# A change to a kernel

A Trainium2 kernel in Tile for eight cores. Each change is traced through the code before it is run; then its result is given, and at the end why.

## The reference

~~~python
import jax, jax.numpy as jnp
from jax import lax
import numpy as np
D_MODEL = 1024
BATCH = 1
SEQ = 1024
DEPTH = 1
D_A = D_MODEL
G_A = 8
GROUP_A = D_A // G_A
CHUNK_A = 128
H_B = 8
DK_B = D_MODEL // H_B
DV_B = D_MODEL // H_B
D_B = H_B * DK_B
CHUNK_B = 64
D_FF = 4 * D_MODEL
IN_WIDTHS = (D_A, D_A, D_B, D_B, D_B, D_B, D_MODEL, D_MODEL)
N_IN = 2 * D_A + 4 * D_B + 2 * D_MODEL
EPS = 1e-6
kernel_name = 'hybrid_sgu_hgrn2_block'
def rms_norm(x, g):
    xf = x.astype(jnp.float32)
    y = xf * lax.rsqrt(jnp.mean(xf * xf, axis=-1, keepdims=True) + EPS)
    return (y * g.astype(jnp.float32)).astype(x.dtype)
def layer_norm(x, g, b):
    xf = x.astype(jnp.float32)
    mu = jnp.mean(xf, axis=-1, keepdims=True)
    xc = xf - mu
    y = xc * lax.rsqrt(jnp.mean(xc * xc, axis=-1, keepdims=True) + EPS)
    return (y * g.astype(jnp.float32) + b.astype(jnp.float32)).astype(x.dtype)
def spatial_gating(u, v, ln_g, ln_b, w_s, b_s):
    B, S, _ = v.shape
    v = layer_norm(v, ln_g, ln_b)
    v = v.reshape(B, S // CHUNK_A, CHUNK_A, G_A, GROUP_A)
    causal = jnp.tril(jnp.ones((CHUNK_A, CHUNK_A), dtype=bool))
    w = jnp.where(causal[None], w_s, jnp.zeros_like(w_s))
    mixed = jnp.einsum('gts,bnsgc->bntgc', w, v) + jnp.transpose(b_s)[None, None, :, :, None]
    return u * mixed.reshape(B, S, D_A)
def hgrn2_chunk_step(state, inputs):
    qc, lfc, kc, vc = inputs
    bcum = jnp.cumsum(lfc, axis=-2)
    causal = jnp.tril(jnp.ones((CHUNK_B, CHUNK_B), dtype=bool))[:, :, None]
    diff = bcum[..., :, None, :] - bcum[..., None, :, :]
    decay = jnp.where(causal, jnp.exp(jnp.where(causal, diff, 0.0)), 0.0)
    scores = jnp.einsum('bhtk,bhsk,bhtsk->bhts', qc, kc, decay)
    o_intra = jnp.einsum('bhts,bhsv->bhtv', scores, vc)
    o_inter = jnp.einsum('bhtk,bhkv->bhtv', qc * jnp.exp(bcum), state)
    b_last = bcum[..., -1:, :]
    new_state = (jnp.exp(b_last[..., 0, :])[..., None] * state
                 + jnp.einsum('bhsk,bhsv->bhkv', kc * jnp.exp(b_last - bcum), vc))
    return new_state, o_intra + o_inter
def hgrn2_mix(q_raw, f_raw, i_raw, g_raw, lb, norm_g):
    B, S, _ = q_raw.shape
    nc = S // CHUNK_B
    q = jax.nn.silu(q_raw.astype(jnp.float32))
    lbf = lb.astype(jnp.float32)
    log_f = jnp.logaddexp(jnp.log(lbf), jnp.log1p(-lbf) + jax.nn.log_sigmoid(f_raw.astype(jnp.float32)))
    k = -jnp.expm1(log_f)
    v = i_raw.astype(jnp.float32)
    def to_chunks(t, dh):
        return t.reshape(B, nc, CHUNK_B, H_B, dh).transpose(1, 0, 3, 2, 4)
    xs = (to_chunks(q, DK_B), to_chunks(log_f, DK_B), to_chunks(k, DK_B), to_chunks(v, DV_B))
    s0 = jnp.zeros((B, H_B, DK_B, DV_B), jnp.float32)
    _, o = lax.scan(hgrn2_chunk_step, s0, xs)
    o = o.transpose(1, 0, 3, 2, 4).reshape(B, S, H_B, DV_B)
    gate = jax.nn.silu(g_raw.astype(jnp.float32)).reshape(B, S, H_B, DV_B)
    o = rms_norm(o, norm_g) * gate
    return o.reshape(B, S, D_B).astype(q_raw.dtype)
def setup_float32(seed: int = 0) -> dict:
    key = jax.random.key(0)
    ks = jax.random.split(key, 20)
    f32 = jnp.float32
    def nrm(k, shape, scale):
        return jax.random.normal(k, shape, f32) * scale
    return {
        'x': jax.random.normal(ks[0], (BATCH, SEQ, D_MODEL), f32),
        'mix_norm_g': 1.0 + nrm(ks[1], (DEPTH, D_MODEL), 0.02),
        'w_in': nrm(ks[2], (DEPTH, D_MODEL, N_IN), D_MODEL ** -0.5),
        'sgu_norm_g': 1.0 + nrm(ks[3], (DEPTH, D_A), 0.02),
        'sgu_norm_b': nrm(ks[4], (DEPTH, D_A), 0.02),
        'w_spatial': nrm(ks[5], (DEPTH, G_A, CHUNK_A, CHUNK_A), CHUNK_A ** -0.5),
        'b_spatial': 1.0 + nrm(ks[6], (DEPTH, G_A, CHUNK_A), 0.02),
        'lower_bounds': nrm(ks[7], (DEPTH, D_B), 0.1),
        'hgrn_norm_g': 1.0 + nrm(ks[8], (DEPTH, DV_B), 0.02),
        'w_branch_a': nrm(ks[9], (DEPTH, D_A, D_MODEL), D_A ** -0.5),
        'w_branch_b': nrm(ks[10], (DEPTH, D_B, D_MODEL), D_B ** -0.5),
        'w_out': nrm(ks[11], (DEPTH, D_MODEL, D_MODEL), D_MODEL ** -0.5),
        'mlp_norm_g': 1.0 + nrm(ks[12], (DEPTH, D_MODEL), 0.02),
        'w_mlp_up': nrm(ks[13], (DEPTH, D_MODEL, D_FF), D_MODEL ** -0.5),
        'w_mlp_down': nrm(ks[14], (DEPTH, D_FF, D_MODEL), D_FF ** -0.5),
        'final_norm_g': 1.0 + nrm(ks[15], (D_MODEL,), 0.02),
    }
def reference_float32(x, mix_norm_g, w_in, sgu_norm_g, sgu_norm_b, w_spatial, b_spatial, lower_bounds,
              hgrn_norm_g, w_branch_a, w_branch_b, w_out, mlp_norm_g, w_mlp_up, w_mlp_down,
              final_norm_g):
    lb_all = jnp.cumsum(jax.nn.softmax(lower_bounds.astype(jnp.float32), axis=0), axis=0)
    lb_all = lb_all - lb_all[0:1]
    for l in range(DEPTH):
        h = rms_norm(x, mix_norm_g[l])
        z = h @ w_in[l]
        parts = []
        start = 0
        for w in IN_WIDTHS:
            parts.append(z[..., start:start + w])
            start += w
        u, v, q_raw, f_raw, i_raw, g_raw, gate_a, gate_b = parts
        a = spatial_gating(jax.nn.gelu(u), jax.nn.gelu(v), sgu_norm_g[l], sgu_norm_b[l],
                           w_spatial[l], b_spatial[l])
        b = hgrn2_mix(q_raw, f_raw, i_raw, g_raw, lb_all[l], hgrn_norm_g[l])
        merged = (jax.nn.sigmoid(gate_a) * (a @ w_branch_a[l])
                  + jax.nn.sigmoid(gate_b) * (b @ w_branch_b[l]))
        x = x + merged @ w_out[l]
        h = rms_norm(x, mlp_norm_g[l])
        x = x + jnp.square(jax.nn.relu(h @ w_mlp_up[l])) @ w_mlp_down[l]
    return rms_norm(x, final_norm_g)
_first_inputs = setup_float32
def setup_float32(seed=0):
    import zlib
    import numpy as np
    out = dict(_first_inputs(seed))
    spreads = {}
    factors = {'mix_norm_g': 3.727,
     'sgu_norm_g': 52.606,
     'sgu_norm_b': 52.483,
     'b_spatial': 33.43,
     'hgrn_norm_g': 32.751,
     'mlp_norm_g': 15.075,
     'final_norm_g': 8.12}
    for name, (base, spread) in spreads.items():
        noise = np.random.default_rng([zlib.crc32(name.encode()), seed]).standard_normal(out[name].shape)
        drawn = base * np.exp(spread * noise) if base else spread * noise
        out[name] = __import__('jax').numpy.asarray(drawn.astype(out[name].dtype))
    for name, factor in factors.items():
        out[name] = (out[name] * factor).astype(out[name].dtype)
    return out
_narrow_inputs = setup_float32
def setup_float32(seed=0):
    out = dict(_narrow_inputs(seed))
    wider = {'sgu_norm_g': 4.99,
     'sgu_norm_b': 4.97,
     'b_spatial': 4.81,
     'hgrn_norm_g': 4.79,
     'final_norm_g': 3.18}
    for name, times in wider.items():
        mean = out[name].mean()
        out[name] = (mean + times * (out[name] - mean)).astype(out[name].dtype)
    return out
_drawn_inputs = setup_float32
def setup_float32(seed=0):
    import zlib
    import numpy as np
    out = dict(_drawn_inputs(seed))
    spreads = {}
    factors = {}
    for name, (base, spread) in spreads.items():
        noise = np.random.default_rng([zlib.crc32(name.encode()), seed]).standard_normal(out[name].shape)
        drawn = base * np.exp(spread * noise) if base else spread * noise
        out[name] = __import__('jax').numpy.asarray(drawn.astype(out[name].dtype))
    for name, factor in factors.items():
        out[name] = (out[name] * factor).astype(out[name].dtype)
    return out
def setup_inputs():
    return {k: jnp.asarray(v).astype(jnp.bfloat16) for k, v in setup_float32(0).items()}
def reference(**inputs):
    out = reference_float32(**{k: v.astype(jnp.float32) for k, v in inputs.items()})
    return jax.tree.map(lambda v: v.astype(jnp.bfloat16), out)
~~~

## The kernel

This version passes the check below. Parts that the changes do not touch are left out, as marked.

~~~python
import concourse.bass as bass
from concourse import mybir
from concourse.libnrt import PhysicalAddress, get_dma_mask_from_physical, logical_to_physical_core_id
from concourse.masks import make_identity
BF = mybir.dt.bfloat16
F32 = mybir.dt.float32
U16 = mybir.dt.uint16
AF = mybir.ActivationFunctionType
OP = mybir.AluOpType
AX = mybir.AxisListType
ET = mybir.EngineType
EPS = 1e-6
DT = 0.3
LOAD0, LOAD_DT = 17.0, 1.9
G8 = [list(range(8))]
def input_shard_spec():
    return {"w_mlp_up": (None, None, "hbm"), "w_mlp_down": (None, "hbm", None)}
def route(arm, to):
    me = arm.logical % 8
    dst = logical_to_physical_core_id(arm.logical - me + to, arm.node_id_4, trn_type="TRN2")
    mask = get_dma_mask_from_physical(arm.pa.phys, dst)
    pa = PhysicalAddress.from_phys(dst)
    return dict(pid=pa.pnc, routing_id=pa.rid, dma_engine_mask=mask), bin(mask).count("1")
def route_count(arm, src):
    frm = logical_to_physical_core_id(arm.logical - arm.logical % 8 + src, arm.node_id_4, trn_type="TRN2")
    return bin(get_dma_mask_from_physical(frm, arm.pa.phys)).count("1")
def kernel(tc, ins, outs):
# ... lines 28 to 34 left out
    ):
        def psum(shape, dt=F32, tag="z"):
            full = pp.tile([128, 512] if dt == F32 else [128, 1024], dt, name=tag, tag=tag, bufs={"z": 3, "ho": 1}.get(tag, 2))
            n = 1
            for d in shape[1:]:
                n *= d
            v = full[: shape[0], :n]
            if len(shape) == 3:
                v = v.rearrange("p (a b) -> p a b", a=shape[1])
            return v
        def big(name):
            return sb.tile([128, 8, 128], BF, name=name, tag="b2", bufs=17)
        def flat(v):
            return v.rearrange("p a b -> p (a b)")
        x = ins["x"][0]
        w_in = ins["w_in"][0]
        xall = wp.tile([128, 8, 1024], BF, name="xall", tag="wch")
        xt = [xall[:, i, :] for i in range(8)]
        xna = wp.tile([128, 8, 1024], BF, name="xna", tag="wch")
        hT = wp.tile([128, 8, 1024], BF, name="hT", tag="wch")
        wz = wp.tile([128, 8, 8, 128], BF, name="wz", tag="wch")
        U, V, Q, F, I, G, GA, GB = range(8)
        def load_wz(j):
            nc.sync.dma_start(
                out=wz[:, :, j, :],
                in_=w_in[:, bass.ds(pid * 128 + j * 1024, 128)].rearrange("(k p) c -> p k c", p=128),
            )
        def load_x(i):
            nc.sync.dma_start(out=xt[i], in_=x[i * 128 : (i + 1) * 128, :])
        vmix = sb.tile([8, 128], BF, name="vmix")
        vecs = sb.tile([9, 128], BF, name="vecs")
# ... lines 66 to 82 left out
        wsp = sb.tile([128, 128], BF, name="wsp")
        nc.sync.dma_start(out=wsp[:], in_=ins["w_spatial"][0][bass.ds(pid, 1)].rearrange("o t s -> (o t) s"))
        lng = sb.tile([128, 128], BF, name="lng")
        lnb = sb.tile([128, 128], BF, name="lnb")
        nc.sync.dma_start(out=lng[:], in_=ins["sgu_norm_g"][0:1, bass.ds(pid * 128, 128)].broadcast_to([128, 128]))
        nc.sync.dma_start(out=lnb[:], in_=ins["sgu_norm_b"][0:1, bass.ds(pid * 128, 128)].broadcast_to([128, 128]))
        bsr = sb.tile([128, 128], BF, name="bsr")
        nc.vector.memset(bsr[:], 0.0)
        nc.sync.dma_start(out=bsr[0:1, :], in_=ins["b_spatial"][0][bass.ds(pid, 1), :])
        xown = sb.tile([128, 1024], BF, name="xown", tag="b2", bufs=17)
        nc.sync.dma_start(out=xown[:], in_=x[bass.ds(pid * 128, 128), :])
        fng = sb.tile([128, 1024], BF, name="fng")
        def chunk(src, after=None):
            t = wp.tile([128, 8, 1024], BF, name="wch", tag="wch")
            if after is not None:
                nc.gpsimd.tensor_copy(t[:, :, 0:1], after)
            for k in range(0, 8, 2):
                load_piece(t, src, k)
            return t
        def load_piece(t, src, k):
            nc.sync.dma_start(out=t[:, k : k + 2, :], in_=src[k * 128 : (k + 2) * 128, :].rearrange("(k p) c -> p k c", p=128))
# ... lines 104 to 106 left out
        ident = sb.tile([128, 128], BF, name="ident")
        ones = sb.tile([128, 128], BF, name="ones")
        mhalf = sb.tile([128, 8], F32, name="mhalf")
        epsc = sb.tile([128, 1], F32, name="epsc")
        warm = sb.tile([128, 1], F32, name="warm")
        gcol = sb.tile([128, 17], F32, name="gcol")
        wspT = sb.tile([128, 128], BF, name="wspT")
        ss = sb.tile([128, 8], F32, name="ss")
        rs = sb.tile([128, 8], F32, name="rs")
        rsh = sb.tile([128, 2, 4], BF, name="rsh")
        rsB = sb.tile([128, 1024], F32, name="rsB", tag="f4", bufs=4)
        xTo = big("xTo")
        xTg = sb.tile([128, 8, 128], F32, name="xTg", tag="f4", bufs=4)
        qraw = sb.tile([128, 1024], BF, name="qraw", tag="b2", bufs=17)
        Qc = sb.tile([128, 1024], BF, name="Qc", tag="b2", bufs=17)
        Kc = sb.tile([128, 1024], BF, name="Kc", tag="b2", bufs=17)
        Ff = sb.tile([128, 1024], F32, name="Ff", tag="f4", bufs=4)
# ... lines 124 to 126 left out
        KT = big("KT")
        bT = sb.tile([128, 1024], BF, name="bT", tag="b2", bufs=17)
        oss = sb.tile([128, 8], F32, name="oss")
        ors = sb.tile([128, 8], F32, name="ors")
        vg = sb.tile([128, 8, 128], F32, name="vg", tag="f4", bufs=4)
        st = sb.tile([128, 8, 6], F32, name="st")
        sta = sb.tile([128, 8, 48], F32, name="sta")
        mv = sb.tile([128, 8, 2], F32, name="mv")
        va = sb.tile([128, 8], F32, name="va")
        nb = sb.tile([128, 8], F32, name="nb")
        uT = sb.tile([128, 1024], BF, name="uT", tag="b2", bufs=17)
        vh = big("vh")
        aT = sb.tile([128, 1024], BF, name="aT", tag="b2", bufs=17)
        gt = sb.tile([128, 2, 1024], BF, name="gt")
        ao, bo, gao, gbo = big("ao"), big("bo"), big("gao"), big("gbo")
        masks = [sb.tile([128, 64 >> l], BF, name=f"mask{l}") for l in range(6)]
        xg_in = sb.tile([128, 8, 128], BF, name="xg_in")
        part_in = sb.tile([128, 8, 128], BF, name="part_in")
        ev = sb.tile([128, 8, 1024], BF, name="ev")
        live = {}
        events = []
        def at(t):
            def put(fn):
                events.append((t, len(events), fn))
                return fn
            return put
        @at(0.0)
        def _():
            nc.vector.memset(ones[:], 1.0)
            make_identity(nc, ident[:])
            nc.vector.memset(mhalf[:], -0.5)
            nc.vector.memset(epsc[:], EPS)
            nc.scalar.activation(warm[:], epsc[:], AF.Sqrt)
        for r, t in enumerate((2.1, 2.2, 2.3, 7.6, 7.7, 7.8, 9.0, 9.1)):
            at(t)(lambda r=r: nc.gpsimd.memset(ev[:, r, :], 0.0))
        @at(0.5)
        def _():
            busy(20)
        def busy(n):
            wps = psum([128, 128])
            for _ in range(n):
                nc.tensor.matmul(wps, lhsT=ones[:], rhs=ones[:], start=True, stop=True)
        for t, n in ((6.3, 12),):
            at(t)(lambda n=n: busy(n))
        @at(2.0)
        def _():
            for l in range(6):
                h = 1 << l
                nc.vector.tensor_reduce(masks[l][:], ident[:].rearrange("p (n two h) -> p n two h", two=2, h=h)[:, :, 0, :], axis=AX.X, op=OP.max)
        def gains(src, lo, hi):
            vt = psum([128, hi - lo], BF, "ho")
            nc.tensor.transpose(vt, src[:], ident[0 : hi - lo, 0 : hi - lo])
            (nc.scalar.copy if lo else nc.vector.tensor_copy)(gcol[:, lo:hi], vt)
        at(5.0)(lambda: gains(vmix, 0, 8))
        at(25.7)(lambda: gains(vecs, 8, 17))
        @at(25.0)
        def _():
            nc.gpsimd.affine_select(wsp[:], wsp[:], pattern=[[-1, 128]], compare_op=OP.is_ge, fill=0.0, base=0, channel_multiplier=1)
        @at(26.6)
        def _():
            wt_ps = psum([128, 128], BF, "ho")
            nc.tensor.transpose(wt_ps, wsp[:], ident[:])
            nc.scalar.copy(wspT[:], wt_ps)
        def square(t, on_act):
            junk = rot.tile([128, 1024], BF, name="junk", tag="junk")
            if on_act:
                nc.scalar.activation(junk[:], xt[t], AF.Square, accum_out=ss[:, t : t + 1])
            else:
                nc.vector.scalar_tensor_tensor(junk[:], xt[t], 1.0, xt[t], op0=OP.mult, op1=OP.mult, accum_out=ss[:, t : t + 1])
        ss3 = sb.tile([128, 2], F32, name="ss3")
        def square3():
            junk = rot.tile([128, 1024], BF, name="junk", tag="junk")
            nc.vector.scalar_tensor_tensor(junk[:, :512], xt[3][:, :512], 1.0, xt[3][:, :512], op0=OP.mult, op1=OP.mult, accum_out=ss3[:, 0:1])
            nc.vector.tensor_scalar(ss3[:, 0:1], ss3[:, 0:1], 1.0 / 1024, EPS, op0=OP.mult, op1=OP.add)
        def rstd_first():
            nc.scalar.activation(rs[:, 0:3], ss[:, 0:3], AF.Sqrt, scale=1.0 / 1024, bias=epsc[:])
            junk = rot.tile([128, 1024], BF, name="junk", tag="junk")
            nc.scalar.activation(junk[:, 512:], xt[3][:, 512:], AF.Square, accum_out=ss3[:, 1:2])
            nc.scalar.activation(rs[:, 3:4], ss3[:, 1:2], AF.Sqrt, scale=1.0 / 1024, bias=ss3[:, 0:1])
        def recip_first():
            nc.vector.reciprocal(rs[:, 0:4], rs[:, 0:4])
            nc.vector.tensor_copy(rsh[:, 0, :], rs[:, 0:4])
            nc.vector.tensor_tensor(rsh[:, 1, :], rs[:, 0:4], rsh[:, 0, :], op=OP.subtract)
        def spread_first():
            pr = psum([128, 4, 128], tag="ho")
            for t in range(4):
                for i in range(2):
                    nc.tensor.matmul(pr[:, t, :], lhsT=rsh[:, i, t : t + 1].broadcast_to([128, 128]), rhs=ident[:], start=(i == 0), stop=(i == 1))
            nc.vector.tensor_copy(rsB[:, :512], flat(pr))
        def scaled(key):
            zn = rot.tile([128, 512], F32, name="zn", tag="t2", bufs=3)
            nc.vector.tensor_tensor(zn[:], live[key], rsB[:, :512], op=OP.mult)
            live[key] = zn[:]
        def rstd(t):
            nc.gpsimd.tensor_scalar(rs[:, t : t + 2], ss[:, t : t + 2], 1.0 / 1024, EPS, op0=OP.mult, op1=OP.add)
            nc.gpsimd.tensor_tensor(rs[:, t : t + 2], rs[:, t : t + 2], mhalf[:, 0:2], op=OP.pow)
        def scale_x(t):
            nc.vector.tensor_scalar(xna[:, t, :], xt[t], rs[:, t : t + 1], None, op0=OP.mult)
        def flip(t, tags):
            hf, i = divmod(t, 4)
            src = xna if hf else xall
            if i == 0:
                live[f"pt{hf}"] = [psum([128, 2, 512], BF, g) for g in tags]
            for k in range(8):
                nc.tensor.transpose(live[f"pt{hf}"][k // 2][:, k % 2, i * 128 : (i + 1) * 128], src[:, t, k * 128 : (k + 1) * 128], ident[:])
        def unflip(hf, k):
            src = live[f"pt{hf}"][k // 2][:, k % 2, :]
            o = hT[:, k, hf * 512 : hf * 512 + 512]
            if k in ((3, 6, 7), (2, 3, 6, 7))[hf]:
                nc.scalar.activation(o, src, AF.Copy, scale=gcol[:, k : k + 1])
            else:
                nc.vector.tensor_scalar(o, src, gcol[:, k : k + 1], None, op0=OP.mult)
        plan = [
            (3.2, square, 0, True), (3.9, square, 1, False), (4.7, square, 2, True), (5.55, square3),
            (5.9, rstd_first), (7.35, recip_first), (7.9, spread_first),
            (3.2, flip, 0, ("h0", "h0", "h1", "h1")), (4.0, flip, 1, ()), (4.8, flip, 2, ()), (5.6, flip, 3, ()),
            (9.4, square, 4, True), (10.9, square, 5, True), (13.7, square, 6, False), (14.7, square, 7, True),
            (12.0, rstd, 4), (14.2, scale_x, 4), (15.3, scale_x, 5), (15.85, rstd, 6), (16.9, scale_x, 6), (17.2, scale_x, 7),
            (15.6, flip, 4, ("h0", "h1", "h1", "ho")), (16.1, flip, 5, ()), (17.85, flip, 6, ()), (18.4, flip, 7, ()),
        ]
        for t, fn, *args in plan:
            at(t)(lambda fn=fn, args=args: fn(*args))
        for k in range(8):
            at((6.1, 6.5, 6.9, 6.8, 7.4, 7.8, 7.4, 7.8)[k])(lambda k=k: unflip(0, k))
            at((19.0, 19.1, 18.95, 19.5, 19.9, 20.3, 20.1, 20.6)[k])(lambda k=k: unflip(1, k))
        at(8.2)(lambda: nc.scalar.activation(warm[:], epsc[:], AF.Sigmoid))
        def early_chunk(n, src):
            for q in range(4):
                @at(LOAD0 + LOAD_DT * (4 * n + q))
                def _(q=q):
                    if q == 0:
                        live["w", n] = wp.tile([128, 8, 1024], BF, name="wch", tag="wch")
                    t = live["w", n]
                    nc.gpsimd.memset(t[:, 2 * q : 2 * q + 2, 0:1], 0.0)
                    load_piece(t, src, 2 * q)
        for n, src in enumerate((ins["w_branch_a"][0], ins["w_branch_b"][0], ins["w_out"][0], w_up[0])):
            early_chunk(n, src)
        def zcol(j, hf, t0, dt=0.29):
            key = ("z", j, hf)
            def mm(k):
                if k == 0:
                    live[key] = psum([128, 512])
                nc.tensor.matmul(live[key], lhsT=wz[:, k, j, :], rhs=hT[:, k, hf * 512 : hf * 512 + 512], start=(k == 0), stop=(k == 7))
            for k in range(8):
                at(t0 + dt * k)(lambda k=k: mm(k))
        def zrow(j, hf, t0, dt=0.29, tiles=range(4)):
            key = ("z", j, hf)
            def mm(i, k2):
                if i == 0 and k2 == 0:
                    live[key] = psum([128, 4, 128])
                t = hf * 4 + i
                for k in range(k2, k2 + 4):
                    nc.tensor.matmul(live[key][:, i, :], lhsT=hT[:, k, t * 128 : (t + 1) * 128], rhs=wz[:, k, j, :], start=(k == 0), stop=(k == 7))
            for i in tiles:
                for k2 in (0, 4):
                    at(t0 + dt * (2 * (i - tiles[0]) + k2 // 4))(lambda i=i, k2=k2: mm(i, k2))
        def half(hf):
            return slice(hf * 512, hf * 512 + 512), slice(hf * 4, hf * 4 + 4)
        def q_in(hf, t0):
            hs, _ = half(hf)
            if hf == 0:
                at(t0)(lambda: scaled(("z", Q, 0)))
                t0 += 0.6
            @at(t0)
            def _():
                z = live["z", Q, hf]
                sq = rot.tile([128, 512], F32, name="sq", tag="t2", bufs=3)
                nc.scalar.activation(sq[:], z, AF.Sigmoid)
                live["sq", hf] = sq
            @at(t0 + 0.5)
            def _():
                nc.vector.tensor_tensor(qraw[:, hs], live["z", Q, hf], live["sq", hf][:], op=OP.mult)
        def f_in(hf, t0, wait, t_pd):
            hs, _ = half(hf)
            if hf == 0:
                at(t0)(lambda: scaled(("z", F, 0)))
                t0 += 0.6
            @at(t0)
            def _():
                nc.scalar.activation(Ff[:, hs], live["z", F, hf], AF.Sigmoid)
                nc.scalar.activation(Kc[:, hs], live["z", F, hf], AF.Sigmoid, scale=-1.0)
            @at(t0 + wait)
            def _():
                nc.vector.tensor_tensor(Qc[:, hs], qraw[:, hs], Ff[:, hs], op=OP.mult)
            @at(t_pd)
            def _():
                pd = psum([128, 4, 128], tag=f"h{hf}")
                for c in range(4):
                    o = hf * 512 + c * 128
                    nc.tensor.matmul(pd[:, c, :], lhsT=Kc[:, o : o + 128], rhs=qraw[:, o : o + 128], start=True, stop=True)
                live["pd", hf] = pd
            @at(t_pd + 0.4)
            def _():
                _, cs = half(hf)
                nc.vector.tensor_tensor(Pm[:, cs, :], live["pd", hf], ident[:].unsqueeze(1).broadcast_to([128, 4, 128]), op=OP.mult)
            live["tot", hf] = Ff[:, hs]
        def level(hf, l, t0):
            hs, cs = half(hf)
            h = 1 << l
            nb = 64 // h
            n2 = 4 * nb
            Qv = Qc[:, hs].rearrange("p (n two h) -> p n two h", two=2, h=h)
            Kv = Kc[:, hs].rearrange("p (n two h) -> p n two h", two=2, h=h)
            @at(t0)
            def _():
                pl = psum([128, 4, 64], tag=f"h{hf}")
                for c in range(4):
                    o = hf * 512 + c * 128
                    nc.tensor.matmul(
                        pl[:, c, :].rearrange("p (n h) -> p n h", h=h),
                        lhsT=Kc[:, o : o + 128],
                        rhs=Qv[:, c * nb : (c + 1) * nb, 1, :],
                        start=True,
                        stop=True,
                    )
                live["pl", hf] = pl
            @at(t0 + 0.25)
            def _():
                tv = live["tot", hf].rearrange("p (n two) -> p n two", two=2)
                nc.gpsimd.tensor_tensor(Kv[:, :, 0, :], Kv[:, :, 0, :], tv[:, :, 1:2].broadcast_to([128, n2, h]), op=OP.mult)
                nc.vector.tensor_tensor(Qv[:, :, 1, :], Qv[:, :, 1, :], tv[:, :, 0:1].broadcast_to([128, n2, h]), op=OP.mult)
            @at(t0 + 0.55)
            def _():
                pl = live["pl", hf]
                if l < 6:
                    nc.vector.copy_predicated(
                        Pm[:, cs, :].rearrange("p c (n two h) -> p c n two h", two=2, h=h)[:, :, :, 1, :],
                        masks[l][:].bitcast(U16).unsqueeze(1).unsqueeze(3).broadcast_to([128, 4, nb, h]),
                        pl.rearrange("p c (n h) -> p c n h", h=h),
                    )
                else:
                    nc.scalar.copy(Pm[0:64, cs, 64:128], pl[0:64])
            @at(t0 + 0.9)
            def _():
                tv = live["tot", hf].rearrange("p (n two) -> p n two", two=2)
                nt = rot.tile([128, n2], F32, name=f"tot{l}", tag=f"tot{l}")
                nc.vector.tensor_tensor(nt[:].unsqueeze(2), tv[:, :, 0:1], tv[:, :, 1:2], op=OP.mult)
                live["tot", hf] = nt[:]
        def keys_out(hf, t0):
            _, cs = half(hf)
            @at(t0)
            def _():
                pk = psum([128, 4, 128], BF, f"h{hf}")
                for c in range(4):
                    o = hf * 512 + c * 128
                    nc.tensor.transpose(pk[:, c, :], Kc[:, o : o + 128], ident[:])
                live["pk", hf] = pk
            @at(t0 + 0.4)
            def _():
                nc.scalar.copy(KT[:, cs, :], live["pk", hf])
            @at(t0 + 1.0)
            def _():
                pu = psum([128, 4, 128], tag=f"h{hf}")
                for c in range(4):
                    nc.tensor.matmul(pu[:, c, :], lhsT=KT[:, hf * 4 + c, :], rhs=Vv[:, hf * 4 + c, :], start=True, stop=True)
                live["pu", hf] = pu
        def chain(hf, t0, dt=0.75, pv=0.0):
            @at(t0 + pv)
            def _():
                live["po", hf] = psum([128, 4, 128], tag="ho")
                for c in range(4):
                    cc = hf * 4 + c
                    nc.tensor.matmul(live["po", hf][:, c, :], lhsT=Pm[:, cc, :], rhs=Vv[:, cc, :], start=(c == 0), stop=False)
            def carry(c):
                cc = hf * 4 + c
                S, pu = live.get("S"), live["pu", hf]
                S2 = rot.tile([128, 128], F32, name="S", tag="S")
                if S is None:
                    nc.vector.tensor_copy(S2[:], pu[:, c, :])
                else:
                    nc.vector.scalar_tensor_tensor(S2[:], S[:], live["tot", hf][:, c : c + 1], pu[:, c, :], op0=OP.mult, op1=OP.add)
                live["S"] = S2
                live["Sb", cc] = rot.tile([128, 128], BF, name="Sb", tag="Sb", bufs=4)
                (nc.scalar.copy if hf else nc.gpsimd.tensor_copy)(live["Sb", cc][:], S2[:])
            def read(c):
                cc = hf * 4 + c
                nc.tensor.matmul(live["po", hf][:, c, :], lhsT=Qc[:, cc * 128 : cc * 128 + 128], rhs=live["Sb", cc - 1][:], start=False, stop=(c == 3))
            for c in range(4):
                if hf * 4 + c < 7:
                    at(t0 + dt * c)(lambda c=c: carry(c))
                if hf * 4 + c > 0:
                    at(t0 + max(dt * c + 0.3, pv + 0.01 * c))(lambda c=c: read(c))
        def heads_out(hf, t0, wait):
            hs, cs = half(hf)
            @at(t0)
            def _():
                for c in range(4):
                    cc = hf * 4 + c
                    junk2 = rot.tile([128, 128], F32, name="junk2", tag="junk2")
                    nc.scalar.activation(junk2[:], live["po", hf][:, c, :], AF.Square, accum_out=oss[:, cc : cc + 1])
            @at(t0 + wait)
            def _():
                nc.gpsimd.tensor_scalar(ors[:, cs], oss[:, cs], 1.0 / 128, EPS, op0=OP.mult, op1=OP.add)
                nc.gpsimd.tensor_tensor(ors[:, cs], ors[:, cs], mhalf[:, 0:4], op=OP.pow)
                if hf == 0:
                    nc.gpsimd.tensor_tensor(ors[:, cs], ors[:, cs], rs[:, 0:4], op=OP.mult)
        def heads_gate(hf, t0, wait=1.1):
            hs, cs = half(hf)
            @at(t0)
            def _():
                bm = rot.tile([128, 4, 128], BF, name="bm", tag="bm")
                for c in range(4):
                    cc = hf * 4 + c
                    nc.vector.scalar_tensor_tensor(bm[:, c, :], live["po", hf][:, c, :], ors[:, cc : cc + 1], sg[:, cc, :], op0=OP.mult, op1=OP.mult)
                live["bm", hf] = bm
            @at(t0 + wait)
            def _():
                pb = psum([128, 4, 128], BF, f"h{hf}")
                for c in range(4):
                    nc.tensor.transpose(pb[:, c, :], live["bm", hf][:, c, :], ident[:])
                live["pb", hf] = pb
            @at(t0 + wait + 0.5)
            def _():
                nc.scalar.activation(bT[:, hs], flat(live["pb", hf]), AF.Copy, scale=gcol[:, 16:17])
        def i_out(hf, t0):
            _, cs = half(hf)
            at(t0)(lambda: rows(hf, Vv, live["z", I, hf], AF.Copy))
        def rows(hf, out, z, fn):
            if hf:
                nc.scalar.activation(out[:, 4:8, :], z, fn)
            else:
                for i in range(4):
                    nc.scalar.activation(out[:, i, :], z[:, i, :], fn, scale=rs[:, i : i + 1])
        def g_out(hf, t0):
            _, cs = half(hf)
            @at(t0)
            def _():
                sgm = rot.tile([128, 4, 128], F32, name="sgm", tag="t2", bufs=3)
                if hf:
                    nc.scalar.activation(sgm[:], live["z", G, hf], AF.Sigmoid)
                else:
                    rows(0, sgm, live["z", G, 0], AF.Sigmoid)
                live["sgm", hf] = sgm
            @at(t0 + (0.6 if hf else 1.5))
            def _():
                nc.vector.tensor_tensor(sg[:, cs, :], live["z", G, hf], live["sgm", hf][:], op=OP.mult)
        def v_out(hf, t0):
            _, cs = half(hf)
            at(t0)(lambda: rows(hf, vg, live["z", V, hf], AF.Gelu_apprx_tanh))
            for i in range(4):
                at(t0 + (1.2 if hf == 0 else 0.6) + 0.2 * i)(lambda i=i: nc.vector.bn_stats(st[:, hf * 4 + i, :], vg[:, hf * 4 + i, :]))
        def v_stats(t0):
            @at(t0)
            def _():
                c_ = live["cc"]
                r = c_.sems[0]
                inc = c_.remote_dma_broadcast_einops(sta[:], st[:].rearrange("p a b -> p (a b)"), remote_sem=r, repeat="R p f -> S p R f")
                c_.wait_inc(r, inc, acquire=[sta[:]])
            for hf in range(2):
                @at(t0 + 5.3 + 0.5 * hf)
                def _(cs=half(hf)[1]):
                    for t in range(cs.start, cs.stop):
                        nc.vector.bn_aggr(mv[:, t, :], sta[:, :, t * 6 : t * 6 + 6])
                    nc.vector.tensor_scalar(va[:, cs], mv[:, cs, 1], EPS, None, op0=OP.add)
                    nc.gpsimd.tensor_tensor(va[:, cs], va[:, cs], mhalf[:, 0:4], op=OP.pow)
                    nc.gpsimd.tensor_tensor(nb[:, cs], mv[:, cs, 0], va[:, cs], op=OP.mult)
                    nc.gpsimd.tensor_scalar(nb[:, cs], nb[:, cs], -1.0, 0.0, op0=OP.mult, op1=OP.add)
        def u_out(hf, t0):
            hs, _ = half(hf)
            if hf == 0:
                at(t0)(lambda: scaled(("z", U, 0)))
                t0 += 0.6
            at(t0)(lambda: nc.scalar.activation(uT[:, hs], live["z", U, hf], AF.Gelu_apprx_tanh))
        def v_mix(t0):
            for hf in range(2):
                hs, cs = half(hf)
                @at(t0 + 1.5 * hf)
                def _(hf=hf, cs=cs):
                    for t in range(hf * 4, hf * 4 + 4):
                        nc.scalar.activation(vh[:, t, :], vg[:, t, :], AF.Identity, scale=va[:, t : t + 1], bias=nb[:, t : t + 1])
                @at(t0 + 1.2 + 1.5 * hf)
                def _(hf=hf, cs=cs):
                    nc.vector.tensor_tensor(vh[:, cs, :], vh[:, cs, :], lng[:].unsqueeze(1).broadcast_to([128, 4, 128]), op=OP.mult)
                    nc.vector.tensor_tensor(vh[:, cs, :], vh[:, cs, :], lnb[:].unsqueeze(1).broadcast_to([128, 4, 128]), op=OP.add)
                @at(t0 + 2.6 + 1.5 * hf)
                def _(hf=hf):
                    pm = psum([128, 4, 128], tag=f"h{hf}")
                    for i in range(4):
                        t = hf * 4 + i
                        nc.tensor.matmul(pm[:, i, :], lhsT=vh[:, t, :], rhs=wspT[:], start=True, stop=False)
                        nc.tensor.matmul(pm[:, i, :], lhsT=ones[:], rhs=bsr[:], start=False, stop=True)
                    live["pm", hf] = pm
                @at(t0 + 3.6 + 1.5 * hf)
                def _(hf=hf, hs=hs):
                    nc.vector.tensor_tensor(aT[:, hs], flat(live["pm", hf]), uT[:, hs], op=OP.mult)
        def gate_out(j, hf, t0):
            hs, _ = half(hf)
            if hf == 0:
                at(t0)(lambda: scaled(("z", GA + j, 0)))
                t0 += 0.6
            at(t0)(lambda: nc.scalar.activation(gt[:, j, hs], live["z", GA + j, hf], AF.Sigmoid))
        def a2a(dst, src, n, t0):
            @at(t0)
            def _():
                c_ = live["cc"]
                r = c_.sems[n]
                inc = c_.remote_dma_broadcast_einops(dst, src, remote_sem=r, rearrange="R p (S t) -> S p R t")
                c_.wait_inc(r, inc, acquire=[dst])
        def own_x(t0):
            for b in range(2):
                @at(t0 + 0.8 * b)
                def _(b=b):
                    pt = psum([128, 4, 128], BF, "h1")
                    for k in range(4):
                        nc.tensor.transpose(pt[:, k, :], xown[:, (b * 4 + k) * 128 : (b * 4 + k + 1) * 128], ident[:])
                    nc.scalar.copy(xTo[:, b * 4 : b * 4 + 4, :], pt)
                    for k in range(b * 4, b * 4 + 4):
                        nc.gpsimd.tensor_scalar(xTg[:, k, :], xTo[:, k, :], gcol[:, 8 + k : 9 + k], 0.0, op0=OP.mult, op1=OP.add)
        zcol(Q, 0, 7.1, 0.27)
        q_in(0, 9.6)
        zcol(F, 0, 10.0, 0.263)
        f_in(0, 12.2, 0.5, 14.9)
        zrow(I, 0, 12.15, 0.263)
        i_out(0, 15.85)
        zrow(G, 0, 14.25, 0.263, range(0, 2))
        zrow(G, 0, 16.65, 0.263, range(2, 4))
        for l, t in enumerate((16.3, 17.7, 19.2, 20.7, 22.1, 23.4, 24.7)):
            level(0, l, t)
        g_out(0, 17.8)
        zrow(V, 0, 18.9, 0.27)
        at(21.2)(lambda: nc.scalar.activation(warm[:], epsc[:], AF.Gelu_apprx_tanh))
        v_out(0, 21.3)
        zrow(V, 1, 21.2, DT)
        v_out(1, 23.6)
        at(24.2)(lambda: nc.scalar.activation(warm[:], epsc[:], AF.Sigmoid))
        v_stats(25.2)
        zcol(Q, 1, 23.6, DT)
        q_in(1, 26.1)
        keys_out(0, 26.0)
        chain(0, 27.2)
        zcol(F, 1, 26.1, DT)
        f_in(1, 28.6, 0.6, 29.8)
        at(29.7)(lambda: nc.scalar.activation(warm[:], epsc[:], AF.Gelu_apprx_tanh))
        heads_out(0, 31.2, 1.0)
        zcol(U, 0, 28.6, DT)
        u_out(0, 31.2)
        for l in range(7):
            level(1, l, 31.0 + 1.35 * l)
        zcol(U, 1, 31.1, DT)
        u_out(1, 33.6)
        at(34.2)(lambda: nc.scalar.activation(warm[:], epsc[:], AF.Sigmoid))
        heads_gate(0, 34.3, 1.6)
        v_mix(34.5)
        a2a(ao[:], aT[:], 2, 39.8)
        zrow(I, 1, 33.6, 0.31)
        i_out(1, 36.2)
        zrow(G, 1, 36.1, 0.31)
        g_out(1, 38.7)
        keys_out(1, 40.8)
        chain(1, 42.0, pv=0.8)
        heads_out(1, 45.0, 0.5)
        heads_gate(1, 46.7, 1.6)
        zcol(GA, 0, 38.6, 0.31)
        gate_out(0, 0, 41.1)
        zcol(GA, 1, 41.2, 0.31)
        gate_out(0, 1, 43.7)
        a2a(gao[:], gt[:, 0, :], 3, 44.3)
        zcol(GB, 0, 43.7, 0.31)
        gate_out(1, 0, 46.2)
        zcol(GB, 1, 46.2, 0.31)
        gate_out(1, 1, 48.7)
        a2a(bo[:], bT[:], 1, 48.9)
        a2a(gbo[:], gt[:, 1, :], 4, 49.3)
        own_x(48.75)
        cc = tc.collective(
            replica_groups=G8,
            shared_outs=[t[:] for t in (sta, bo, ao, gao, gbo, xg_in, part_in, ev)],
            sems=13,
        )
        with cc as c_:
            live["cc"] = c_
            with tc.manual_schedule(engines={ET.PE, ET.DVE, ET.Activation, ET.Pool}):
                for _, _, fn in sorted(events, key=lambda e: e[:2]):
                    fn()
            wa, wb, wo, wu0 = (live["w", n] for n in range(4))
            wu = [wu0, chunk(w_up[1], gbo[:, :, 0:1])]
            def branch(w, act, tags=("z", "z"), halves=False):
                res = [psum([128, 4, 128], tag=g) for g in tags]
                for ks in (range(4), range(4, 8)) if halves else (range(8),):
                    for b in range(2):
                        for m in range(4):
                            n = b * 4 + m
                            for k in ks:
                                nc.tensor.matmul(res[b][:, m, :], lhsT=w[:, k, n * 128 : (n + 1) * 128], rhs=act[:, k, :], start=(k == 0 and (m == 0 or not halves)), stop=(k == 7 and (m == 3 or not halves)))
                return res
            ma = sb.tile([128, 8, 128], F32, name="ma", tag="f4", bufs=4)
            for b, p in enumerate(branch(wa, ao)):
                nc.vector.tensor_tensor(ma[:, b * 4 : b * 4 + 4, :], p, gao[:, b * 4 : b * 4 + 4, :], op=OP.mult)
            mt = big("mt")
            pB = branch(wb, bo, ("h1", "z"))
            for b in range(2):
                for m in range(0, 4, 2):
                    n = b * 4 + m
                    mb = rot.tile([128, 2, 128], F32, name="mb", tag="mb", bufs=2)
                    nc.vector.tensor_tensor(mb[:], pB[b][:, m : m + 2, :], gbo[:, n : n + 2, :], op=OP.mult)
                    nc.vector.tensor_tensor(mt[:, n : n + 2, :], mb[:], ma[:, n : n + 2, :], op=OP.add)
            x2g = sb.tile([128, 8, 128], BF, name="x2g", tag="b2", bufs=17)
            x2T = sb.tile([128, 8, 128], BF, name="x2T", tag="b2", bufs=17)
            for b, p in enumerate(branch(wo, mt, halves=True)):
                for m in range(4):
                    n = b * 4 + m
                    nc.vector.scalar_tensor_tensor(x2g[:, n, :], p[:, m, :], gcol[:, 8 + n : 9 + n], xTg[:, n, :], op0=OP.mult, op1=OP.add)
                nc.vector.tensor_tensor(x2T[:, b * 4 : b * 4 + 4, :], p, xTo[:, b * 4 : b * 4 + 4, :], op=OP.add)
            for arm in tc.SwitchCoreId([ET.Pool], n=128):
                kw, n_eng = route(arm, (arm.logical % 8) ^ 1)
# ... lines 632 to 635 left out
            for who, act in enumerate((x2g, xg_in)):
                hid = sb.tile([128, 16, 128], BF, name=f"hid{who}")
                hids.append(hid)
                for j in range(2):
                    for b, p in enumerate(branch(wu[j], act, halves=(who == 0 and j == 0))):
                        rl = rot.tile([128, 4, 128], F32, name="rl", tag="t2", bufs=3)
# ... lines 642 to 645 left out
            for h in range(2):
# ... lines 647 to 649 left out
                x2 = sb.tile([64, 1024], F32, name=f"x2{h}", tag="f4", bufs=4)
                nc.vector.tensor_copy(x2[:], flat(px))
                s2 = sb.tile([64, 1], F32, name=f"s2{h}")
                r2 = sb.tile([64, 1], F32, name=f"r2{h}")
                junk3 = rot.tile([64, 1024], BF, name="junk", tag="junk")
                nc.scalar.activation(junk3[:], x2[:], AF.Square, accum_out=s2[:])
                nc.vector.tensor_scalar(s2[:], s2[:], 1.0 / 1024, EPS, op0=OP.mult, op1=OP.add)
                nc.vector.reciprocal(r2[:], s2[:])
                x2s.append(x2)
                r2s.append(r2)
            nc.scalar.activation(warm[:64], r2s[1][:], AF.Sqrt)
            def down(hid, t0, n, q, between=None):
                p = psum([128, 2, n])
                for m in range(2):
                    o = (2 * q + m) * 128
                    for k in range(16):
                        if m == 1 and k == 10 and between is not None:
                            between()
                        nc.tensor.matmul(p[:, m, :], lhsT=wd[k // 8][:, k % 8, o : o + 128], rhs=hid[:, k, t0 : t0 + n], start=(k == 0), stop=(k == 15))
                return p
# ... lines 670 to 681 left out
            for h in range(2):
                x2, r2 = x2s[h], r2s[h]
                x3 = sb.tile([64, 1024], F32, name=f"x3{h}", tag="f4", bufs=4)
                x3g = sb.tile([64, 1024], F32, name=f"x3g{h}", tag="f4", bufs=4)
                s3 = sb.tile([64, 4], F32, name=f"s3{h}")
                sp = sb.tile([64, 1], F32, name=f"sp{h}")
                r3 = sb.tile([64, 1], F32, name=f"r3{h}")
                of = sb.tile([64, 1024], BF, name=f"of{h}", tag="b2", bufs=17)
                live["x3", h] = (x2, r2, x3, x3g, s3, sp, r3, of)
            def finish(h, q):
# ... lines 692 to 697 left out
                junk4 = rot.tile([64, 256], BF, name="junk4", tag="junk4")
# ... lines 699 to 729 left out
            with tc.manual_schedule(engines={ET.PE}):
                last = None
                for h in range(2):
                    for q in range(4):
                        p = down(hids[0], h * 64, 64, q, None if last is None else lambda: finish(*last))
                        dn = rot.tile([128, 2, 64], BF, name="dn", tag="dn")
# ... lines 736 to 740 left out
~~~

## The check

Each version is built for the chip and then run in the instruction-level simulator with its race detector on. The run must end, and the outputs must be finite and agree with the reference within bounds. A version can fail by a data race, a semaphore race, a deadlock, NaN or inf, wrong values, a read of memory that it has not written, or a refusal by the build. The simulator fills memory that was never written with NaN and refuses most reads of bytes that still belong to an earlier tile. Tile gives a tile its slot at its first write; tiles of one tag take their slots in the order in which the code first writes them, while other ready work may be reordered; a deadlock over slots is found when the kernel is built. The race detector takes semaphore waits and drains, with what follows from them, as order. Queue order serves between TensorE's matmuls and transposes, except in the row-tile case below; on another engine it does not order a compute instruction's write after an earlier compute instruction's read, whatever the distance. It also counts as data races, when nothing orders them, two engines on one PSUM bank and 32-partition quadrant, reads included; two matmuls from different row tiles of one tiling mode into one bank and quadrant; and two Pool instructions in which different Q7 cores both read or both write the same 16 partitions, the cores being counted from each operand's start partition. A wait on an engine's compute instruction covers its earlier compute instructions. Most reads of SBUF or PSUM bytes last written under another tensor's name are refused, padding included.

## Change 1, to the kernel above

~~~diff
--- before.py
+++ after.py
@@ -178,11 +178,11 @@
             nc.tensor.transpose(vt, src[:], ident[0 : hi - lo, 0 : hi - lo])
             (nc.scalar.copy if lo else nc.vector.tensor_copy)(gcol[:, lo:hi], vt)
         at(5.0)(lambda: gains(vmix, 0, 8))
-        at(25.7)(lambda: gains(vecs, 8, 17))
-        @at(25.0)
+        at(23.9)(lambda: gains(vecs, 8, 17))
+        @at(23.8)
         def _():
             nc.gpsimd.affine_select(wsp[:], wsp[:], pattern=[[-1, 128]], compare_op=OP.is_ge, fill=0.0, base=0, channel_multiplier=1)
-        @at(26.6)
+        @at(25.5)
         def _():
             wt_ps = psum([128, 128], BF, "ho")
             nc.tensor.transpose(wt_ps, wsp[:], ident[:])
@@ -197,11 +197,13 @@
         def square3():
             junk = rot.tile([128, 1024], BF, name="junk", tag="junk")
             nc.vector.scalar_tensor_tensor(junk[:, :512], xt[3][:, :512], 1.0, xt[3][:, :512], op0=OP.mult, op1=OP.mult, accum_out=ss3[:, 0:1])
+        def mean3():
             nc.vector.tensor_scalar(ss3[:, 0:1], ss3[:, 0:1], 1.0 / 1024, EPS, op0=OP.mult, op1=OP.add)
         def rstd_first():
             nc.scalar.activation(rs[:, 0:3], ss[:, 0:3], AF.Sqrt, scale=1.0 / 1024, bias=epsc[:])
             junk = rot.tile([128, 1024], BF, name="junk", tag="junk")
             nc.scalar.activation(junk[:, 512:], xt[3][:, 512:], AF.Square, accum_out=ss3[:, 1:2])
+        def rstd3():
             nc.scalar.activation(rs[:, 3:4], ss3[:, 1:2], AF.Sqrt, scale=1.0 / 1024, bias=ss3[:, 0:1])
         def recip_first():
             nc.vector.reciprocal(rs[:, 0:4], rs[:, 0:4])
@@ -237,18 +239,18 @@
             else:
                 nc.vector.tensor_scalar(o, src, gcol[:, k : k + 1], None, op0=OP.mult)
         plan = [
-            (3.2, square, 0, True), (3.9, square, 1, False), (4.7, square, 2, True), (5.55, square3),
-            (5.9, rstd_first), (7.35, recip_first), (7.9, spread_first),
+            (3.2, square, 0, True), (3.9, square, 1, False), (4.7, square, 2, True), (5.55, square3), (6.45, mean3),
+            (5.9, rstd_first), (6.6, rstd3), (7.35, recip_first), (7.9, spread_first),
             (3.2, flip, 0, ("h0", "h0", "h1", "h1")), (4.0, flip, 1, ()), (4.8, flip, 2, ()), (5.6, flip, 3, ()),
-            (9.4, square, 4, True), (10.9, square, 5, True), (13.7, square, 6, False), (14.7, square, 7, True),
-            (12.0, rstd, 4), (14.2, scale_x, 4), (15.3, scale_x, 5), (15.85, rstd, 6), (16.9, scale_x, 6), (17.2, scale_x, 7),
-            (15.6, flip, 4, ("h0", "h1", "h1", "ho")), (16.1, flip, 5, ()), (17.85, flip, 6, ()), (18.4, flip, 7, ()),
+            (9.4, square, 4, True), (10.9, square, 5, True), (15.4, square, 6, False), (14.7, square, 7, True),
+            (12.0, rstd, 4), (13.85, scale_x, 4), (14.6, scale_x, 5), (16.6, rstd, 6), (17.5, scale_x, 6), (17.6, scale_x, 7),
+            (15.3, flip, 4, ("h0", "h1", "h1", "ho")), (15.8, flip, 5, ()), (18.7, flip, 6, ()), (19.2, flip, 7, ()),
         ]
         for t, fn, *args in plan:
             at(t)(lambda fn=fn, args=args: fn(*args))
         for k in range(8):
             at((6.1, 6.5, 6.9, 6.8, 7.4, 7.8, 7.4, 7.8)[k])(lambda k=k: unflip(0, k))
-            at((19.0, 19.1, 18.95, 19.5, 19.9, 20.3, 20.1, 20.6)[k])(lambda k=k: unflip(1, k))
+            at((19.8, 20.0, 20.0, 20.3, 20.5, 21.3, 21.0, 21.5)[k])(lambda k=k: unflip(1, k))
         at(8.2)(lambda: nc.scalar.activation(warm[:], epsc[:], AF.Sigmoid))
         def early_chunk(n, src):
             for q in range(4):
@@ -473,14 +475,15 @@
                 inc = c_.remote_dma_broadcast_einops(sta[:], st[:].rearrange("p a b -> p (a b)"), remote_sem=r, repeat="R p f -> S p R f")
                 c_.wait_inc(r, inc, acquire=[sta[:]])
             for hf in range(2):
-                @at(t0 + 5.3 + 0.5 * hf)
+                @at(t0 + 5.6 + 1.5 * hf)
                 def _(cs=half(hf)[1]):
                     for t in range(cs.start, cs.stop):
                         nc.vector.bn_aggr(mv[:, t, :], sta[:, :, t * 6 : t * 6 + 6])
                     nc.vector.tensor_scalar(va[:, cs], mv[:, cs, 1], EPS, None, op0=OP.add)
                     nc.gpsimd.tensor_tensor(va[:, cs], va[:, cs], mhalf[:, 0:4], op=OP.pow)
-                    nc.gpsimd.tensor_tensor(nb[:, cs], mv[:, cs, 0], va[:, cs], op=OP.mult)
-                    nc.gpsimd.tensor_scalar(nb[:, cs], nb[:, cs], -1.0, 0.0, op0=OP.mult, op1=OP.add)
+                @at(t0 + 7.0 + 1.5 * hf)
+                def _(cs=half(hf)[1]):
+                    nc.vector.scalar_tensor_tensor(nb[:, cs], mv[:, cs, 0], -1.0, va[:, cs], op0=OP.mult, op1=OP.mult)
         def u_out(hf, t0):
             hs, _ = half(hf)
             if hf == 0:
@@ -533,61 +536,62 @@
                     for k in range(b * 4, b * 4 + 4):
                         nc.gpsimd.tensor_scalar(xTg[:, k, :], xTo[:, k, :], gcol[:, 8 + k : 9 + k], 0.0, op0=OP.mult, op1=OP.add)
         zcol(Q, 0, 7.1, 0.27)
-        q_in(0, 9.6)
-        zcol(F, 0, 10.0, 0.263)
-        f_in(0, 12.2, 0.5, 14.9)
-        zrow(I, 0, 12.15, 0.263)
-        i_out(0, 15.85)
-        zrow(G, 0, 14.25, 0.263, range(0, 2))
-        zrow(G, 0, 16.65, 0.263, range(2, 4))
-        for l, t in enumerate((16.3, 17.7, 19.2, 20.7, 22.1, 23.4, 24.7)):
+        q_in(0, 9.5)
+        zcol(F, 0, 9.7, 0.263)
+        f_in(0, 11.9, 0.5, 14.9)
+        zrow(I, 0, 11.85, 0.263)
+        i_out(0, 15.8)
+        zrow(G, 0, 14.0, 0.263, range(0, 2))
+        zrow(G, 0, 16.4, 0.29, range(2, 4))
+        for l, t in enumerate((16.4, 17.9, 19.4, 20.9, 22.3, 23.7, 25.0)):
             level(0, l, t)
-        g_out(0, 17.8)
-        zrow(V, 0, 18.9, 0.27)
-        at(21.2)(lambda: nc.scalar.activation(warm[:], epsc[:], AF.Gelu_apprx_tanh))
-        v_out(0, 21.3)
-        zrow(V, 1, 21.2, DT)
-        v_out(1, 23.6)
-        at(24.2)(lambda: nc.scalar.activation(warm[:], epsc[:], AF.Sigmoid))
-        v_stats(25.2)
-        zcol(Q, 1, 23.6, DT)
-        q_in(1, 26.1)
-        keys_out(0, 26.0)
-        chain(0, 27.2)
-        zcol(F, 1, 26.1, DT)
-        f_in(1, 28.6, 0.6, 29.8)
-        at(29.7)(lambda: nc.scalar.activation(warm[:], epsc[:], AF.Gelu_apprx_tanh))
-        heads_out(0, 31.2, 1.0)
-        zcol(U, 0, 28.6, DT)
-        u_out(0, 31.2)
+        g_out(0, 17.7)
+        at(18.8)(lambda: nc.scalar.activation(warm[:], epsc[:], AF.Gelu_apprx_tanh))
+        zrow(V, 0, 17.6, 0.27, range(0, 2))
+        zrow(V, 0, 19.8, 0.27, range(2, 4))
+        v_out(0, 22.2)
+        zcol(U, 0, 21.0, 0.28)
+        u_out(0, 23.3)
+        zrow(V, 1, 23.3, 0.3)
+        v_out(1, 25.8)
+        at(26.3)(lambda: nc.scalar.activation(warm[:], epsc[:], AF.Sigmoid))
+        v_stats(27.3)
+        zcol(Q, 1, 25.7, 0.32)
+        q_in(1, 28.4)
+        keys_out(0, 26.7)
+        chain(0, 28.0, pv=0.4)
+        zcol(F, 1, 28.3, 0.31)
+        f_in(1, 30.9, 0.6, 32.2)
+        heads_out(0, 31.95, 1.0)
+        at(32.0)(lambda: nc.scalar.activation(warm[:], epsc[:], AF.Gelu_apprx_tanh))
+        zcol(U, 1, 30.8, 0.29)
+        u_out(1, 33.2)
+        at(33.7)(lambda: nc.scalar.activation(warm[:], epsc[:], AF.Sigmoid))
         for l in range(7):
-            level(1, l, 31.0 + 1.35 * l)
-        zcol(U, 1, 31.1, DT)
-        u_out(1, 33.6)
-        at(34.2)(lambda: nc.scalar.activation(warm[:], epsc[:], AF.Sigmoid))
-        heads_gate(0, 34.3, 1.6)
-        v_mix(34.5)
-        a2a(ao[:], aT[:], 2, 39.8)
-        zrow(I, 1, 33.6, 0.31)
-        i_out(1, 36.2)
-        zrow(G, 1, 36.1, 0.31)
-        g_out(1, 38.7)
-        keys_out(1, 40.8)
-        chain(1, 42.0, pv=0.8)
-        heads_out(1, 45.0, 0.5)
-        heads_gate(1, 46.7, 1.6)
-        zcol(GA, 0, 38.6, 0.31)
-        gate_out(0, 0, 41.1)
-        zcol(GA, 1, 41.2, 0.31)
-        gate_out(0, 1, 43.7)
-        a2a(gao[:], gt[:, 0, :], 3, 44.3)
-        zcol(GB, 0, 43.7, 0.31)
-        gate_out(1, 0, 46.2)
-        zcol(GB, 1, 46.2, 0.31)
-        gate_out(1, 1, 48.7)
-        a2a(bo[:], bT[:], 1, 48.9)
-        a2a(gbo[:], gt[:, 1, :], 4, 49.3)
-        own_x(48.75)
+            level(1, l, 33.4 + 1.25 * l)
+        zrow(I, 1, 33.1, 0.3)
+        i_out(1, 35.6)
+        heads_gate(0, 35.9, 1.8)
+        v_mix(37.3)
+        a2a(ao[:], aT[:], 2, 43.2)
+        zrow(G, 1, 35.5, 0.3)
+        g_out(1, 38.0)
+        zcol(GA, 0, 37.9, 0.3)
+        gate_out(0, 0, 40.3)
+        zcol(GA, 1, 40.3, 0.3)
+        gate_out(0, 1, 42.8)
+        a2a(gao[:], gt[:, 0, :], 3, 43.4)
+        keys_out(1, 42.1)
+        chain(1, 43.3, dt=0.6, pv=0.6)
+        heads_out(1, 45.6, 0.5)
+        heads_gate(1, 47.4, 1.8)
+        zcol(GB, 0, 42.7, 0.31)
+        gate_out(1, 0, 45.3)
+        zcol(GB, 1, 45.2, 0.31)
+        gate_out(1, 1, 47.7)
+        a2a(gbo[:], gt[:, 1, :], 4, 48.3)
+        a2a(bo[:], bT[:], 1, 49.9)
+        own_x(47.75)
         cc = tc.collective(
             replica_groups=G8,
             shared_outs=[t[:] for t in (sta, bo, ao, gao, gbo, xg_in, part_in, ev)],
~~~

### Trace

1. The diff, in order.
- `gains(vecs, 8, 17)` moves 25.7→23.9, the `wsp` mask 25.0→23.8, the `wspT` transpose 26.6→25.5: PSUM tag "ho" (1 slot), `gcol[:, 8:17]`, `wsp`.
- `square3` and `rstd_first` are each split; new `mean3` (6.45) and `rstd3` (6.6): `ss3`, `rs[:, 3:4]`.
- `plan` and `unflip(1, k)` times move: `ss`, `rs`, `xna`, `hT`, PSUM h0/h1/ho.
- `v_stats` gets later times, and `nb` becomes one DVE `scalar_tensor_tensor` instead of two Pool instructions.
- The whole z / level / chain / a2a timetable moves: PSUM z (3 slots), h0, h1 (2 each), ho (1), tags t2, Sb, S; `gbo` is now sent before `bo`.

2. Rule for the test. Events run sorted by time, then by registration, so a moved event is wrong if a read now precedes its write, or if a tile needs a slot whose last reader sits behind it in a cycle. Each is tested with numbers.

3. First-half statistics. `square3` 5.55 writes `ss3[:, 0:1]`; `rstd_first` 5.9 writes `rs[:, 0:3]` and `ss3[:, 1:2]`; `mean3` 6.45 rewrites column 0; `rstd3` 6.6 reads both columns; `recip_first` 7.35 reads `rs[:, 0:4]`. All writes come first. `mean3` and `rstd3` use the names as plan entries with no arguments, which `fn(*args)` accepts. Closed.

4. Second-half statistics. Squares 4 (9.4), 5 (10.9), 7 (14.7), 6 (15.4). `rstd` 4 at 12.0 reads `ss[:, 4:6]`, complete at 10.9. `rstd` 6 at 16.6 reads `ss[:, 6:8]`, complete at 15.4. `scale_x` 13.85, 14.6, 17.5, 17.6 follow their `rstd`. Flips 15.3, 15.8, 18.7, 19.2 follow their `scale_x`. The earliest `unflip(1, ...)` is 19.8, after flip 7. The last is 21.5; the first reader of that half of `hT` is `zrow(V, 1, 23.3)`. Squares 6 and 7 swap in the `junk` tag; each tile has one instruction as its only accessor, so a wait there only looks backward.

5. Tag z, last read against the allocation three later.
- Q0 read 9.5, G0 allocated 14.0. F0 11.9, V0 17.6. I0 15.8, U0 21.0. G0 19.2, V1 23.3.
- V0 22.2, Q1 25.7. U0 23.3, F1 28.3. V1 25.8, U1 30.8. Q1 28.9, I1 33.1.
- F1 30.9, G1 35.5. U1 33.2, GA0 37.9. I1 35.6, GA1 40.3. G1 38.6, GB0 42.7. GA0 40.3, GB1 45.2.
Every reader precedes. Matmuls before their readers: Q0 ends 8.99 <9.5; F0 11.54 <11.9; G0's second part 17.27 <17.7; V0 20.61 <22.2; U0 22.96 <23.3; V1 25.4 <25.8; Q1 27.94 <28.4; F1 30.47 <30.9; U1 32.83 <33.2; I1 35.2 <35.6; G1 37.6 <38.0; GB1 47.37 <47.7.

6. V0 is now split into `range(0, 2)` and `range(2, 4)`. Does the second call allocate again? `if i == 0 and k2 == 0` holds only in the first. Each `start=(k == 0)` clears the bank's written-bits, but the earlier columns are finished groups; the Trainium skill's PSUM page says bits are cleared, not data. Closed.

7. Tag h0. `pd` 14.9 (read 15.3), `pt1[0]` 15.3 (read to 20.0), `pl` level 0 at 16.4 (read 16.95), level 1 at 17.9, level 2 at 19.4. Does level 1 need `pt1[0]`'s slot, whose flips 6 and 7 come later on PE? Slots come from a free pool, and the level-0 slot is free at 16.95; level 2 likewise takes the level-1 slot, read at 18.45. Later: `pk` 26.7, `pu` 27.7, `pb` 37.7, `pm` 39.9, each with at most two live.

8. Tag h1. `pt1[1]` and `pt1[2]` are read by 21.3. `pd` 32.2, read 32.6; levels 33.4 + 1.25 l, each read 0.55 later. `pl` level 6 at 40.9 (read 41.45), `pm` 41.4 (read 42.4): two live. `pk` 42.1 takes the level-6 slot; `pu` 43.1 follows the `pk` read 42.5. `pu` is last read at 44.5; `own_x` 47.75 and 48.55, `pb` 49.2. No third live tile.

9. Tag ho, one slot. `pt1[3]` is read by 21.5; `gains` allocates 23.9 and copies at once; `wt_ps` 25.5 copies at once; `po` half 0 at 28.4, last read by `heads_gate` at 35.9; `po` half 1 at 43.9. The moved `gains` does not land in the middle of `pt1[3]`. The mask at 23.8 precedes the 25.5 transpose. Closed.

10. Chain 0: `pv=0.4` puts `po` at 28.4; reads at 29.05, 29.8, 30.55 come after it; carries 28.0, 28.75, 29.5 supply `Sb` 0, 1, 2. Chain 1, dt 0.6: carries 43.3, 43.9, 44.5; reads 43.9, 44.2, 44.8, 45.4. Does read 0 tie with `po`? Both are `t0 + 0.6`; `po` is registered earlier, so it goes first. Read 3 uses `Sb` 6 from 44.5. `Sb` has 4 slots: `Sb` 4 at 43.3 needs `Sb` 0, read at 29.05. `heads_out` 45.6 follows the `stop`.

11. Levels to keys. Half 0: last level's Pool and DVE writes 25.25, total 25.9; `keys_out` 26.7. Half 1: 41.15, 41.8; `keys_out` 42.1. `Qc` for half 1 is written 31.5, `pd` 32.2, first level 33.4. `Vv` for half 1 is written 35.6, read 43.1.

12. `v_stats`. `bn_stats` ends at 24.0 and 27.0, the send is at 27.3. Aggregates 32.9 and 34.4, `nb` at 34.3 and 35.8, `v_mix` 37.3. Is the new instruction legal and equal? `nb[:, cs]`, `mv[:, cs, 0]`, `va[:, cs]` are all [128, 4] in SBUF at partition 0, and VectorE takes an immediate scalar: (mean · −1) · va, as before. `va` is written by Pool earlier in program order, so Tile inserts the semaphore. `nb` in `level` is a local and does not shadow this one.

13. Tag t2, three slots, in order: zn Q0 9.5, sq0 10.1, zn F0 11.9, sgm0 17.7, zn U0 23.3, sq1 28.4, sgm1 38.0, zn GA0 40.3, zn GB0 45.3. Releases 10.6, 10.6, 13.0 at latest, 19.2, 23.9, 28.9 all precede the reuse three later.

14. Exchanges. `aT` done 42.4, `ao` sent 43.2. `gt` 0 done 42.8, sent 43.4. `gt` 1 done 47.7, sent 48.3. `bT` done 49.7, sent 49.9. Do `gbo` and `bo`, now swapped, share a semaphore? They use `c_.sems[4]` and `c_.sems[1]`, and all cores run the same order. `chunk(w_up[1], gbo[:, :, 0:1])` comes after.

15. Tag wch: the pool's buffer count is left out. Could the Pool memset of the fourth chunk at 39.8 wait on `hT`, holding back the level-6 Pool multiply, now 41.15 instead of 39.35? Under such a count the old timetable already closed a cycle: the pool waits for the last GB matmul at 48.37, behind the transposes at 48.3, which need `ors` from Pool at 45.5, behind the memset. As it was built, the fourth chunk takes a slot other than `hT` and `wz`; `xall` and `xna` are last read at 17.6 and 19.2, long before. For the first chunk at 17.0, a wait on `xall` would need only DVE work at 17.6, whose `rstd` sits at 16.6 on Pool, so no cycle.

16. Forecast. No reader moved before its writer, and no slot wait turned into a cycle. The riskiest new access is the level-1 `pl` at 17.9 while `pt1[0]` stays live to 20.0; it closes on `@at(t0 + 0.55)`, which frees the level-0 bank at 16.95. The version is expected to pass.

Verdict before the run: it passes the check (chance of passing: 89 in 100).

### Result

The version passed the check.

## Why change 1 passed

A near version gave wrong values:

~~~text
AssertionError: relative error 3.604709e-01 > 2e-2
assert 0.36047088923641724 < 0.02
~~~

From that version to this one:

~~~diff
--- before.py
+++ after.py
@@ -204,4 +204,5 @@
             junk = rot.tile([128, 1024], BF, name="junk", tag="junk")
             nc.scalar.activation(junk[:, 512:], xt[3][:, 512:], AF.Square, accum_out=ss3[:, 1:2])
+        def rstd3():
             nc.scalar.activation(rs[:, 3:4], ss3[:, 1:2], AF.Sqrt, scale=1.0 / 1024, bias=ss3[:, 0:1])
         def recip_first():
@@ -240,5 +241,5 @@
         plan = [
             (3.2, square, 0, True), (3.9, square, 1, False), (4.7, square, 2, True), (5.55, square3), (6.45, mean3),
-            (5.9, rstd_first), (7.35, recip_first), (7.9, spread_first),
+            (5.9, rstd_first), (6.6, rstd3), (7.35, recip_first), (7.9, spread_first),
             (3.2, flip, 0, ("h0", "h0", "h1", "h1")), (4.0, flip, 1, ()), (4.8, flip, 2, ()), (5.6, flip, 3, ()),
             (9.4, square, 4, True), (10.9, square, 5, True), (15.4, square, 6, False), (14.7, square, 7, True),
~~~

The rule comes from the code. `events` run sorted by time, and Tile orders accesses as traced, so an event that reads too early, from bytes of the tile that an earlier event has already written, gets the older value with no error.

The place most easily broken is `ss3[:, 0:1]`. `square3` at 5.55 leaves in it the raw sum of squares of 512 columns. Only `mean3`, at 6.45, turns that into sum/1024 + EPS. The Sqrt that takes `bias=ss3[:, 0:1]` must come later. In the passing version `(6.6, rstd3)` puts it there, ahead of `recip_first` at 7.35. The original kernel kept the scaling inside `square3` at 5.55, ahead of `rstd_first` at 5.9.

The near version moved only the scaling. Its Sqrt stayed inside `rstd_first` at 5.9, so the bias was the raw sum, about 512 for the normally drawn `x`, instead of about 0.5. After `recip_first`, `rs[:, 3:4]` is near 0.04 rather than near 1 (estimated by hand, not run). `spread_first` carries it into `rsB`, and `rows` uses it as `scale=rs[:, i : i + 1]`, so 128 of the 1024 rows are projected wrongly.

The values stay finite and every access is ordered. The run therefore reports only `relative error 3.604709e-01 > 2e-2`. The message names no line, but the two versions differ only in this split.

On a chip. No chip run of this version is shown, and a pass in the simulator leaves that open.

The trace in hindsight. Step 3 decided it: it ordered the accesses of `ss3` as 5.55, 5.9, 6.45, 6.6, with the read of `rs` at 7.35 after them, and closed exactly the read that the near version breaks. The times recounted in steps 4 to 14 agree with the code. Step 16 named the `pl` of level 1 as the riskiest access; that access holds as step 7 argued. Step 15 rested on a left-out buffer count for tag wch, and inferred the fourth chunk's slot from the old version having been built. The result settles that doubt for the build and the simulator.

To carry over. When one event of a timed schedule is split so that a rescaling in place moves later, check that every read of the rescaled buffer, a `bias=` operand included, moves behind it.
